# A change to a kernel

A Trainium2 kernel in raw Bass. Each change is traced through the code before it is run; then its result is given, and at the end why.

## The inputs

From the reference program:

~~~python
D_MODEL = 2048
BATCH = 1
SEQ = 256
DEPTH = 1
D_MIX = D_MODEL
HG_DK = 128
HG_DV = 128
HG_WIDTH = D_MIX // 2
HG_HEADS = HG_WIDTH // HG_DV
HG_QK = HG_HEADS * HG_DK
GDN_DK = 128
GDN_DV = 128
GDN_WIDTH = D_MIX - HG_WIDTH
GDN_HEADS = GDN_WIDTH // GDN_DV
GDN_QK = GDN_HEADS * GDN_DK
CONV_K = 4
CHUNK = 64
D_FF = 4 * D_MODEL
N_MOD = 6
EPS = 1e-6
HG_COLS = 2 * HG_QK + 2 * HG_WIDTH
GDN_CONV_CH = 2 * GDN_QK + GDN_WIDTH
GDN_COLS = GDN_CONV_CH + GDN_WIDTH + 2 * GDN_HEADS
IN_COLS = HG_COLS + GDN_COLS
HEAD_DIM = 64
Q_BLOCK = 128
RMS_EPS = 1e-6
MASK_VALUE = -1e30
ALIBI_MAX_EXP = 8.0
FOX_HEADS = 7
NSA_HEADS = 8
NSA_KV_GROUPS = 2
NSA_CMP_LEN = 32
NSA_CMP_STRIDE = 16
NSA_SEL_BLOCK = 64
NSA_TOP_N = 16
NSA_WINDOW = 512
NSA_FORCE_SCORE = 1e4
DIL_CONFIGS = ((128, 1), (512, 4), (2048, 16))
DIL_HEADS_PER_GROUP = 3
DIL_HEADS = DIL_HEADS_PER_GROUP * len(DIL_CONFIGS)
DIFF_HEADS = 4
DIFF_QK_DIM = 64
DIFF_V_DIM = 2 * DIFF_QK_DIM
NSA_KV = NSA_KV_GROUPS * HEAD_DIM
def setup_inputs(seed=0):
    out = dict(first_inputs(seed))
    for name, value in second_inputs(seed + 1).items():
        if name != "x":
            out[name + "_2"] = value
    return out
def setup_inputs(seed=0):
    import zlib
    import numpy as np
    out = dict(_drawn_inputs(seed))
    spreads = {}
    factors = {'post_mix_norm': 3.46,
     'pre_ffn_norm': 3.545,
     'post_ffn_norm': 3.823,
     'hg_norm': 4.441,
     'gdn_norm': 5.573,
     'ada_b_2': 2.953,
     'norm_mix_g_2': 8.0,
     'norm_ffn_g_2': 8.0,
     'fox_f_bias_2': 40.287,
     'nsa_cmp_pos_2': 7.829,
     'diff_lambda_2': 6.421,
     'diff_subln_g_2': 49.244,
     'final_norm_g_2': 21.22}
    for name, (base, spread) in spreads.items():
        noise = np.random.default_rng([zlib.crc32(name.encode()), seed]).standard_normal(out[name].shape)
        drawn = base * np.exp(spread * noise) if base else spread * noise
        out[name] = __import__('jax').numpy.asarray(drawn.astype(out[name].dtype))
    for name, factor in factors.items():
        out[name] = (out[name] * factor).astype(out[name].dtype)
    return out
~~~

## The kernel

This version passes the check below. Parts that the changes do not touch are left out, as marked.

~~~python
from contextlib import ExitStack
import numpy as np
import concourse.bass as bass
from concourse import mybir
ALU = mybir.AluOpType
ACT = mybir.ActivationFunctionType
AX = mybir.AxisListType
F32 = mybir.dt.float32
F32R = mybir.dt.float32r
I32 = mybir.dt.int32
P = 128
SEQ = 256
# ... lines 13 to 18 left out
TURN = 8
KG = 4
CW = 512
NT = CW // P
# ... lines 23 to 36 left out
C_POS = VEC_AT["pos"]
# ... lines 38 to 48 left out
def bcast(ap, n, axis=1):
    a = ap.unsqueeze(axis)
    return a.to_broadcast(list(a.shape[:axis]) + [n] + list(a.shape[axis + 1:]))
class Stream:
    def __init__(self, source, unit, turns, first):
        self.source, self.unit, self.turns, self.first = source, unit, turns, first
        self.groups = unit * turns
def by_columns(w, chunk0=0):
# ... lines 57 to 67 left out
    src = stream.source(i, q)
# ... lines 69 to 84 left out
def phase_setup(nc, core, t, ada):
# ... lines 86 to 88 left out
    with ExitStack() as ctx:
        x_in, vec_in, c_in, small_in, ones_done, ident_done, vec_t, c_t, x_t, x_free, made = (
            ctx.enter_context(nc.semaphore(n)) for n in
# ... lines 92 to 214 left out
FIRST_ASLOTS = 16
AGROUPS = KT // AK
# ... lines 217 to 219 left out
def add_bias(nc, core, which, chunk, chunks):
    at, n = NT * chunk, NT * chunks
    bias = (C_BADA, C_BADA2)[which] + at
    sums = ada_column(which, chunk)
    return nc.vector.tensor_tensor(core.mod[:, which, at:at + n], core.ps[:, ADA_BANK, sums:sums + n],
                                   core.cols[:, bias:bias + n], ALU.add)
class Ada:
    def __init__(self, ctx, nc, core, parts, turns, slots=ASLOTS, ring=None):
        self.slots, self.landed = slots, core.ada_landed[slots]
        self.nc, self.core, self.turns = nc, core, turns
        self.parts = [(w.rearrange("(g k p) n -> p g k n", p=P, k=AK), which, chunk0, stride)
                      for w, which, chunk0, stride in parts]
        self.per_turn = len(parts)
# ... lines 233 to 236 left out
        sb = lambda name, shape: ctx.enter_context(nc.sbuf_tensor(name, shape, F32))
        self.ring = ring if ring is not None else sb(f"ada_weights_{self.chunks0}", [P, slots, AK, CW])
        self.acc = sb(f"ada_sums_{self.chunks0}", [P, self.per_turn, 2, CW])
    def load(self, queue, i, q):
        w, _, chunk0, stride = self.parts[q // AGROUPS]
# ... lines 242 to 257 left out
    def step(self, dve, i, s):
        nc, core, n = self.nc, self.core, self.per_turn
        c, k = s // KT, s % KT
        which = self.parts[c][1]
# ... lines 262 to 268 left out
        acc = self.acc[:, c, k % 2, :]
# ... lines 270 to 281 left out
    def sum_partitions(self, pe, i):
        nc, core = self.nc, self.core
        for c, (_, which, chunk0, stride) in enumerate(self.parts):
            pe.wait_ge(core.ada_sums_ready, i * self.per_turn + (self.chunks0 + c + 1))
            for j in range(NT):
                column = i * (NT * stride) + (ada_column(which, chunk0) + j)
                ins = nc.tensor.matmul(core.ps[:, ADA_BANK, bass.ds(column, 1)], self.acc[:, c, 0, j * P:(j + 1) * P],
                                       core.ones[:, 0:1], start=True, stop=True, skip_group_check=True)
# ... lines 290 to 300 stand in the diff
    pe.wait_ge(core.landed[g % RING], 16 * (g // RING + 1))
    for k in range(KG):
        kt = KG * kg + k
# ... lines 304 to 339 left out
        ins = nc.tensor.matmul(core.ps[:, bank, 0:SEQ], core.ones[:], core.big[:, k, :],
                               start=(k == 0), stop=(k == KT - 1))
    ins.then_inc(sums_ready, 1)
def phase_norm(nc, core, gain, which=None, shift=None, scale=None, summed=False):
# ... lines 344 to 394 left out
def phase_residual_norm(nc, core, y, gain, gate):
    n0 = core.norms
    core.norms += 1
    with ExitStack() as ctx:
# ... lines 399 to 416 left out
        def _(dve):
# ... lines 418 to 425 left out
            for n in range(4):
                nc.vector.tensor_tensor(core.hT[:, 4 * n:4 * n + 4, :], y[:, 4 * n:4 * n + 4, :],
                                        bcast(rs[:], 4), ALU.mult).then_inc(scaled, 1)
# ... lines 429 to 436 left out
def phase_split_product(nc, core, name, following, chunk_steps, ada=None, ada_turns=None):
    st = core.streams[name]
    tr0, f0 = core.tiles_ready_n, list(core.claimed)
    g0, x0 = core.split_groups, core.split_phases
    chunks = len(chunk_steps)
# ... lines 442 to 447 stand in the diff
    with ExitStack() as ctx:
        with_ada = (ada_turns or st.turns) if ada else 0
        ring = None if keep_h or wide else core.hT[:].rearrange("p a b -> p (a b)").rearrange(
            "p (s k n) -> p s k n", s=ASLOTS, k=AK)
        ada = Ada(ctx, nc, core, ada, with_ada, ring=ring) if ada else None
# ... lines 453 to 458 stand in the diff
            return core.ps[:, 2 * c + nt // 2, (nt % 2) * SEQ:(nt % 2 + 1) * SEQ]
        def tile_done(eng, i, c, nt):
# ... lines 461 to 467 stand in the diff
                for nt in range(NT):
                    tile_done(eng, i, c, nt)
                    step(eng, i, NT * c + nt, acc(c, nt)).then_inc(core.free[c], 1)
# ... lines 471 to 476 left out
        def _(act):
            def high_x(n):
                if not wide:
                    tiles = slice(4 * n, 4 * n + 4)
                    nc.scalar.activation(x[:, tiles, 0, :], core.hT[:, tiles, :], ACT.Copy).then_inc(core.x_high, 1)
            def high(i, q):
# ... lines 483 to 505 stand in the diff
            turn(st.turns - 1)
            empty(act, "act", st.turns - 1, chunks - 1)
        @block.vector
        def _(dve):
            def low_x(n):
                if not wide:
                    tiles = slice(4 * n, 4 * n + 4)
                    dve.wait_ge(core.x_high, 4 * x0 + n + 1)
                    nc.vector.tensor_tensor(x[:, tiles, 1, :], core.hT[:, tiles, :], x[:, tiles, 0, :].bitcast(F32),
# ... lines 515 to 525 stand in the diff
                        ins.then_inc(core.used, 1)
                    else:
                        ins.then_inc(core.low_ready, 1 if take == 1 else KG - 1)
                    if with_sums and 0 < q < st.unit - 1:
                        n, slots, at = ada.per_turn * KT, KG * (st.unit - 2) // take, (KG * (q - 1) + k) // take
                        for s in range(n * at // slots, n * (at + 1) // slots):
                            ada.step(dve, i, s)
# ... lines 533 to 539 stand in the diff
            for n in range(1, 4):
# ... lines 541 to 551 stand in the diff
                ada.add_biases(dve)
        @block.tensor
# ... lines 554 to 569 stand in the diff
                        for nt in range(NT):
                            if first and nt % 2 == 0:
                                pe.wait_ge(core.free[c], i * NT + (f0[c] + nt + 2))
                            nc.tensor.matmul(accs[nt], w[:, held, 0, cols[nt]], xk[:, 0, :],
                                             start=(first and nt % 2 == 0), stop=False, skip_group_check=True)
                        if k < KG - take:
                            pe.wait_ge(core.low_ready, i * ((KG - 1) * st.unit) + ((KG - 1) * (g0 + q) + k + 1))
                        else:
                            pe.wait_ge(core.used, i * st.unit + (st.first + q + 1))
                        for nt in range(NT):
# ... lines 580 to 583 left out
                            if last and nt == 1:
# ... lines 585 to 593 stand in the diff
                if ring is not None:
# ... lines 595 to 602 left out
class Banks:
    COUNT = 6
    def __init__(self, ctx, nc, uses):
        self.at, self.order = {}, []
# ... lines 607 to 611 left out
        self.filled = ctx.enter_context(nc.semaphore("bank_filled"))
        self.emptied = {e: ctx.enter_context(nc.semaphore(f"bank_emptied_{e}")) for e in seen}
# ... lines 614 to 616 left out
        before = self.at[name] - self.COUNT
# ... lines 618 to 620 left out
    def wait_filled(self, eng, name):
        eng.wait_ge(self.filled, self.at[name] + 1)
MID_CHUNK, MID_CHUNKS = 16, 2
def phase_hgrn(nc, core, conv):
    big, ps = core.big, core.ps
# ... lines 626 to 853 left out
    big, ps = core.big, core.ps
# ... lines 855 to 883 left out
        rows = ctx.enter_context(nc.sbuf_tensor("gdn_rows", [HH, 6, SEQ], F32))
# ... lines 885 to 1075 left out
                    ins = nc.vector.tensor_scalar(KTOK[:, 4 * n + j, :], quad_ps(("kt", n))[:, j, :],
                                                  pc[:, 5, 4 * n + j:4 * n + j + 1], None, ALU.mult)
# ... lines 1078 to 1181 left out
HD = 64
FOX, NSA, DIL, DIFF, GROUPS = 7, 8, 9, 4, 2
N_CMP = SEQ // 16 - 1
# ... lines 1185 to 1187 left out
T_FOXQ, T_FOXK, T_NSAQ, T_CMPK, T_CMPV, T_SLCK, T_WINK, T_DILQ, T_DILK, T_DIFFQ, T_DIFFK = (
# ... lines 1189 to 1230 left out
        at, width, _ = IN_2[2 * i + q // 4]
# ... lines 1232 to 1238 left out
def attention_packs():
# ... lines 1240 to 1265 left out
        packs.append(("diff", maps, outs, None))
# ... lines 1267 to 1273 stand in the diff
        self.banks, self.order, self.at = banks, [], {}
        self.claimed, self.released = {"act": 0, "dve": 0}, {"act": 0, "dve": 0}
        self.filled = ctx.enter_context(nc.semaphore(f"{name}_filled"))
        self.emptied = {e: ctx.enter_context(nc.semaphore(f"{name}_emptied_{e}")) for e in self.claimed}
    def claim(self, pe, name, engine):
        before = len(self.order) - len(self.banks)
        if before >= 0:
            by, n = self.order[before]
            pe.wait_ge(self.emptied[by], n)
        self.claimed[engine] += 1
        self.at[name] = len(self.order)
        self.order.append((engine, self.claimed[engine]))
        return self.bank(name)
    def bank(self, name):
        return self.banks[self.at[name] % len(self.banks)]
    def wait_filled(self, eng, name):
        eng.wait_ge(self.filled, self.at[name] + 1)
        return self.bank(name)
    def releases(self, engine, name):
        self.released[engine] += 1
        assert self.order[self.at[name]] == (engine, self.released[engine])
        return self.emptied[engine]
class Pace:
    def __init__(self, programs):
        self.slot, self.programs = -1, programs
    def until(self, slot):
        while self.slot < slot:
            yield
    def at(self, slot):
        self.slot = slot
        for program in self.programs:
            next(program, None)
def phase_mixer(nc, core, mix, t):
    st = core.streams["in_2"]
    g0, x0 = core.split_groups, core.split_phases
    big, ps, tok = core.big, core.ps, tokens(core)
    chunks = [placed(pieces) for _, _, pieces in IN_2]
# ... lines 1311 to 1313 left out
    N = len(packs)
# ... lines 1315 to 1319 left out
    def row_tile(c, kt):
        return KG * (g0 + 4 * c) + kt
    with ExitStack() as ctx:
        s = {n: ctx.enter_context(nc.semaphore(n)) for n in steps}
        for_scores = Ring(ctx, nc, "scores_bank", (3, 4))
        for_turned = Ring(ctx, nc, "turned_bank", (5, 6))
        for_heads = Ring(ctx, nc, "heads_bank", (7,))
        sb = lambda name, shape, dt=F32: ctx.enter_context(nc.sbuf_tensor(name, shape, dt))
# ... lines 1328 to 1331 left out
        hid, kc = sb("cmp_hidden", [HD, 4 * N_CMP]), sb("cmp_keys", [P, N_CMP])
        sc, cst = sb("cmp_scores", [P, NSA * TT, N_CMP]), sb("cmp_stats", [P, 4, NSA * TT])
# ... lines 1334 to 1342 stand in the diff
        cmpi = PT[:, 1, PAIRED:PAIRED + TT * N_CMP].rearrange("p (t c) -> p t c", t=TT).bitcast(I32)
# ... lines 1344 to 1351 left out
        def _(pe):
            def chunk_ready(c):
                pe.wait_ge(s["evicted"], uses_before[c + 1])
            def lambda_():
                yield from pace.until(26)
                pe.wait_ge(s["lam_ready"], 1)
                bank = for_heads.claim(pe, "lambda", "dve")
# ... lines 1359 to 1381 stand in the diff
                ins.then_inc(for_turned.filled, 1)
                bank = for_turned.claim(pe, "cmp_values", "act")
                for g in range(GROUPS):
                    ins = nc.tensor.matmul(ps[0:N_CMP, bank, g * HD:(g + 1) * HD],
# ... lines 1386 to 1392 stand in the diff
                    rows = slice(g * HD, (g + 1) * HD)
                    bank = for_scores.claim(pe, ("cmp_scores", g), "dve")
                    for n in range(4 * TT):
                        ins = nc.tensor.matmul(ps[:, bank, n * N_CMP:(n + 1) * N_CMP],
                                               big[rows, T_NSAQ + n // TT, (n % TT) * P:(n % TT + 1) * P],
# ... lines 1398 to 1404 stand in the diff
                    for j in range(4):
                        ins = nc.tensor.transpose(ps[0:N_CMP, bank, j * P:(j + 1) * P], sc[:, 4 * n + j, :],
                                                  core.ident[:])
                    ins.then_inc(for_turned.filled, 1)
            def fox_gates():
                yield from pace.until(68)
                chunk_ready(C_FOXV)
                bank = for_heads.claim(pe, "fox_logits", "dve")
                for c in range(TT):
                    ins = nc.tensor.transpose(ps[0:FOX, bank, c * P:(c + 1) * P], tok[:, c, V_FOXF:V_FOXF + FOX],
                                              core.ident[:])
                ins.then_inc(for_heads.filled, 1)
                yield from pace.until(85)
                bank = for_heads.claim(pe, "fox_columns", "dve")
                pe.wait_ge(s["f_cum"], 1)
                for c in range(TT):
                    ins = nc.tensor.transpose(ps[:, bank, c * FOX:(c + 1) * FOX], frow[:, 2, c * P:(c + 1) * P],
                                              core.ident[0:FOX, 0:FOX])
                ins.then_inc(for_heads.filled, 1)
            def pack(n):
# ... lines 1425 to 1475 left out
            for c, banks in enumerate(chunks):
                chunk_width = IN_2[c][1]
                for kt in range(KT):
# ... lines 1479 to 1485 left out
                    for u, units in enumerate(banks):
# ... lines 1487 to 1489 left out
                        for j, ((kind, at, width, *_), part, col, n) in enumerate(units):
# ... lines 1491 to 1493 left out
                            else:
                                first, _ = _stationary(chunk_width, at, width)
# ... lines 1496 to 1511 left out
        def _(act):
# ... lines 1513 to 1520 left out
            def high_x(n):
                tiles = slice(4 * n, 4 * n + 4)
                nc.scalar.activation(x[:, tiles, 0, :], core.hT[:, tiles, :], ACT.Copy).then_inc(core.x_high, 1)
            def load_compress_weights():
                act.wait_ge(core.x_low, 4 * x0 + 4)
# ... lines 1526 to 1531 stand in the diff
                chunk_width = IN_2[c][1]
                act.wait_ge(core.parts_used, row_tile(c + 1, 0))
                for u, units in enumerate(chunks[c]):
                    bank = (uses_before[c] + u) % DENSE
                    for (kind, at, width, *rest), part, col, n in units:
                        if kind == "t":
                            for at, n, dst in rest[0]:
                                ins = nc.scalar.activation(tok[:, part, dst:dst + n],
                                                           ps[:, bank, col + at:col + at + n], ACT.Copy)
                        elif kind == "pair":
                            for h in range(2 * rest[0], 2 * rest[0] + 2):
                                r, g = h % 2 * HD, h // (NSA // GROUPS) * HD
                                ins = nc.scalar.activation(big[g:g + HD, T_NSAQ + h % 4, :],
                                                           ps[r:r + HD, bank, col:col + SEQ], ACT.Copy, scale=rest[1])
                        else:
                            tile, scale = rest
                            _, row = _stationary(chunk_width, at, width)
                            ins = nc.scalar.activation(big[0:width, tile, :], ps[row:row + width, bank, col:col + SEQ],
                                                       ACT.Copy, scale=scale)
                    ins.then_inc(s["evicted"], 1)
            def lambda_():
                yield from pace.until(14)
                act.wait_ge(s["lam_sums"], 1)
                nc.scalar.activation(lam[0:1, 1, 0:2], lam[0:1, 0, HD:HD + 2], ACT.Exp).then_inc(s["lam_exp"], 1)
            def compress():
                yield from pace.until(22)
# ... lines 1558 to 1571 stand in the diff
                    ins = nc.scalar.activation(kc[rows, :], ps[rows, bank, g * N_CMP:(g + 1) * N_CMP], ACT.Copy)
                ins.then_inc(for_turned.releases("act", "cmp_keys"), 1)
                bank = for_turned.wait_filled(act, "cmp_values")
                act.wait_ge(s["masks_ready"], 1)
# ... lines 1576 to 1586 stand in the diff
                    act.sem_inc(s["maps_cmp_ready"], 1)
            def fox_gates():
                yield from pace.until(77)
                act.wait_ge(s["f_z"], 1)
                a.link(act, nc.scalar.activation(frow[:, 1, :], frow[:, 1, :], ACT.Exp))
                nc.scalar.activation(frow[:, 1, :], frow[:, 1, :], ACT.Ln, bias=core.one[0:FOX, :]
                                     ).then_inc(s["f_exp"], 1)
            def pack(n):
# ... lines 1595 to 1610 left out
                for i in range(0, columns, 512):
# ... lines 1612 to 1614 left out
                    nc.scalar.activation(PT[:, b, i:i + size], ps[:, bank, 0:size], ACT.Copy
                                         ).then_inc(for_turned.releases("act", ("maps", n, i // 512)), 1)
                for u, pair in enumerate(pairs[n]):
                    yield from pace.until(start + 34 + 5 * u)
                    bank = for_heads.wait_filled(act, ("heads", n, u))
                    for y, (row, width, _) in enumerate(pair):
                        rows = slice(row % P, row % P + width)
# ... lines 1622 to 1628 stand in the diff
                    g = st.first + 4 * c + kg
# ... lines 1630 to 1633 left out
                    act.wait_ge(core.parts_used, row_tile(c, kt) - (KG - 1))
                    nc.scalar.activation(w[:, k, 0, 0:width], core.ring[:, g % RING, k, 0:width], ACT.Copy
                                         ).then_inc(core.high_ready, 1)
# ... lines 1637 to 1644 stand in the diff
            act.wait_ge(for_heads.emptied["act"], for_heads.claimed["act"])
# ... lines 1646 to 1656 left out
        def _(pool):
            nc.gpsimd.iota(disti[:, 0:P], [[-1, P]], base=0, channel_multiplier=1)
# ... lines 1659 to 1664 stand in the diff
                for c, (lo, hi) in enumerate(halves):
# ... lines 1666 to 1675 left out
        def _(dve):
# ... lines 1677 to 1682 left out
            def lambda_():
                yield from pace.until(9)
                dve.wait_ge(mix.w_in, 16 * 6)
                lv = mix.lam_rows[:].rearrange("p (a d) -> p a d", a=4)
                for n in range(2):
                    v.link(dve, nc.vector.tensor_tensor(lam[0:1, 1, 0:HD], lv[:, 2 * n, :], lv[:, 2 * n + 1, :],
                                                        ALU.mult))
                    v.link(dve, nc.vector.tensor_reduce(lam[0:1, 0, HD + n:HD + n + 1], lam[0:1, 1, 0:HD], AX.X,
                                                        ALU.add))
                dve.sem_inc(s["lam_sums"], 1)
                yield from pace.until(20)
                dve.wait_ge(s["lam_exp"], 1)
                v.link(dve, nc.vector.tensor_tensor(lam[0:1, 0, HD:HD + 1], lam[0:1, 1, 1:2], lam[0:1, 1, 0:1],
                                                    ALU.subtract))
                nc.vector.tensor_scalar(lam[0:1, 0, HD:HD + 1], lam[0:1, 0, HD:HD + 1], -LAM_INIT, None, ALU.add
                                        ).then_inc(s["lam_ready"], 1)
                yield from pace.until(31)
                bank = for_heads.wait_filled(dve, "lambda")
                nc.vector.tensor_copy(mix.neg_lam[:], ps[:, bank, 0:1]).then_inc(for_heads.releases("dve", "lambda"), 1)
            def distances():
# ... lines 1703 to 1713 left out
                nc.vector.tensor_scalar(mix.fox_mask[:], mix.dist[:, 0], 0.5 * FAR, -FAR, ALU.is_ge, ALU.mult)
# ... lines 1715 to 1731 stand in the diff
                        h, at = 4 * g + j, j * TT * N_CMP
# ... lines 1733 to 1737 left out
                    dve.sem_inc(for_scores.releases("dve", ("cmp_scores", g)), 1)
# ... lines 1739 to 1745 stand in the diff
                dve.wait_ge(s["gates_ready"], 1)
# ... lines 1747 to 1755 left out
            def fox_gates():
                yield from pace.until(73)
                bank = for_heads.wait_filled(dve, "fox_logits")
                v.link(dve, nc.vector.tensor_scalar(frow[:, 0, :], ps[0:FOX, bank, 0:SEQ], mix.fox_bias[:], None,
                                                    ALU.add))
                dve.sem_inc(for_heads.releases("dve", "fox_logits"), 1)
                v.link(dve, nc.vector.tensor_scalar(frow[:, 1, :], frow[:, 0, :], -1.0, None, ALU.mult))
                nc.vector.tensor_tensor(frow[:, 1, :], frow[:, 1, :], frow[:, 0, :], ALU.min).then_inc(s["f_z"], 1)
                yield from pace.until(82)
                dve.wait_ge(s["f_exp"], 1)
                v.link(dve, nc.vector.tensor_scalar(frow[:, 0, :], frow[:, 0, :], 0.0, None, ALU.min))
                v.link(dve, nc.vector.tensor_tensor(frow[:, 1, :], frow[:, 1, :], frow[:, 0, :], ALU.subtract))
                v.link(dve, nc.vector.memset(frow[:, 0, :], 1.0))
                nc.vector.tensor_tensor_scan(frow[:, 2, :], frow[:, 0, :], frow[:, 1, :], 0.0, ALU.mult, ALU.add
                                             ).then_inc(s["f_cum"], 1)
                yield from pace.until(90)
                bank = for_heads.wait_filled(dve, "fox_columns")
                nc.vector.tensor_copy(mix.fox_cum[:], ps[:, bank, 0:TT * FOX].rearrange("p (c h) -> p c h", c=TT)
                                      ).then_inc(for_heads.releases("dve", "fox_columns"), 1)
# ... lines 1775 to 1850 left out
def mixer_memory(nc, core, ctx):
    mix = Core()
    sb = lambda name, shape: ctx.enter_context(nc.sbuf_tensor(name, shape, F32))
    mix.W1 = core.hT[:].rearrange("p a b -> p (a b)").rearrange("p (a l o) -> p a l o", a=2, l=32)
    mix.dist, mix.fox_mask = sb("distances", [P, 4, PAIRED]), sb("fox_mask", [P, PAIRED])
    mix.dist_cmp, mix.valid_cmp = sb("dist_cmp", [P, TT, N_CMP]), sb("valid_cmp", [P, TT, N_CMP])
    mix.fox_cum, mix.gates = sb("fox_cum", [P, TT, FOX]), sb("nsa_gates", [P, TT, 3 * NSA])
    mix.neg_lam, mix.fox_bias = sb("neg_lambda", [P, 1]), sb("fox_bias", [FOX, 1])
    mix.lam_rows = sb("lambda_rows", [1, 4 * HD])
    mix.W2 = sb("cmp_w2", [HD, 2, 2 * HD])
    mix.VC = sb("cmp_values", [16, 3 * HD])
    mix.w_in = ctx.enter_context(nc.semaphore("small_weights_in"))
    return mix
def build(nc, t, out):
    with ExitStack() as ctx:
        core = Core()
        sb = lambda name, shape, dt=F32: ctx.enter_context(nc.sbuf_tensor(name, shape, dt))
        sem = lambda name: ctx.enter_context(nc.semaphore(name))
        core.ps = ctx.enter_context(nc.psum_tensor("accumulators", [P, 8, 512], F32))
        core.xT = sb("x_t", [P, KT, SEQ])
        core.hT = sb("h_t", [P, KT, SEQ])
        core.big = sb("wide", [P, 64, SEQ])
        core.ring = sb("weights", [P, RING, KG, CW])
        core.cols = sb("small_vectors", [P, N_VEC])
        core.mod = sb("modulation", [P, 2, NMOD])
        core.c_act = sb("c_act", [P, 2 * KT])
        core.aff = sb("affine", [P, 1, KT])
        core.ident, core.ones = (sb(n, [P, P]) for n in ("ident", "ones"))
        core.pick = sb("pick", [HH, HH, P])
        core.eps, core.one = sb("eps", [P, 1]), sb("one", [P, 1])
        core.used = sem("weights_used")
        core.landed = [sem(f"weights_landed_{s}") for s in range(RING)]
        core.free = [sem("low_accumulators_free"), sem("high_accumulators_free")]
        core.tile_ready, core.relu_steps = sem("tile_ready"), sem("relu_steps")
        core.act, core.dve, core.pool = (Chain(sem(f"{n}_steps")) for n in ("scalar", "vector", "pool"))
        core.x_high, core.x_low, core.high_ready, core.low_ready, core.parts_used = (
            sem(n) for n in ("x_high_ready", "x_low_ready", "high_ready", "low_ready", "parts_used"))
        core.split_groups, core.split_phases = 0, 0
        core.tiles_ready_n, core.claimed = 0, [0, 0]
        core.ada_chunks, core.norms = 0, 0
        core.norm_sems = [sem(n) for n in ("squares_ready", "sums_ready", "mean_ready", "root_ready", "scaled")]
        core.ada_landed = {n: [sem(f"ada_landed_{n}_{s}") for s in range(n)] for n in (ASLOTS, FIRST_ASLOTS)}
        core.ada_landed_n = {ASLOTS: 0, FIRST_ASLOTS: 0}
        core.ada_steps, core.ada_sums_ready, core.ada_sums_taken = (
            sem(f"ada_{n}") for n in ("steps", "sums_ready", "sums_taken"))
        core.streams, at = {}, 0
        w_ff2 = t["w_ff2"][0].rearrange("(g k p) n -> p g k n", p=P, k=KG)
        w_down = t["ffn_w_down_2"][0].rearrange("(g k p) n -> p g k n", p=P, k=KG)
        gate, up = (t[n][0].rearrange("(g k p) n -> p g k n", p=P, k=KG) for n in ("ffn_w_gate_2", "ffn_w_up_2"))
        w_ada, w_ada_2 = t["w_ada"][0], t["ada_w_2"][0]
        mid = w_ada.rearrange("(g k p) n -> p g k n", p=P, k=KG)
        for name, source, unit, turns in (
                ("in_1", by_columns(t["w_in"][0]), TURN, 8),
# ... lines 1904 to 1915 stand in the diff
            return lambda eng, i, tile, acc: nc.scalar.activation(
                dst[:, bass.ds(i * (2 * NT) + tile, 1), :], acc.unsqueeze(1), ACT.Copy)
# ... lines 1918 to 1924 left out
        def square_relu(eng, i, tile, acc):
# ... lines 1926 to 1933 stand in the diff
        for_mixing = lambda name, shape: mixing.enter_context(nc.sbuf_tensor(name, shape, F32))
        core.lb = for_mixing("lower_bounds", [P, 2, HH])
        core.incl, core.strict = (for_mixing(n, [P, P]) for n in ("incl", "strict"))
        core.up_mask, core.low_mask = (for_mixing(n, [P, len(LEVELS), P]) for n in ("up_mask", "low_mask"))
        core.keep = for_mixing("keep", [P, SEQ])
        core.gates = for_mixing("gates", [HH, 4 * SEQ])
        core.gdn_cols = for_mixing("gdn_cols", [HH, 4])
        core.w_gates = for_mixing("w_gates", [P, KT, 2 * HH])
        with ExitStack() as first:
            ada = Ada(first, nc, core, [(w_ada, 0, 0, 2), (w_ada, 0, 1, 2)], 4, FIRST_ASLOTS)
            phase_setup(nc, core, t, ada)
            phase_ada_first(nc, core, ada)
        phase_norm(nc, core, C_PREMIX, 0, 0, KT, summed=True)
        phase_split_product(nc, core, "in_1", "ada_mid", on("act", into(core.big)), ada=[(w_ada, 0, 8, 1)])
        with nc.sbuf_tensor("convolved", [P, 3 * HH, SEQ], F32) as conv:
            phase_hgrn(nc, core, conv)
# ... lines 1950 to 1961 stand in the diff
# ... lines 1962 to 1986 left out
~~~

## The check

Each version is built for the chip and then run in the instruction-level simulator with its race detector on. The run must end, and the outputs must be finite and agree with the reference within bounds. A version can fail by a data race, a semaphore race, a deadlock, NaN or inf, wrong values, a read of memory that it has not written, or a refusal by the build. The simulator fills memory that was never written with NaN and refuses most reads of bytes that still belong to an earlier tile.

## Change 1, to the kernel above

~~~diff
--- before.py
+++ after.py
@@ -290,11 +290,9 @@
             ins.then_inc(core.ada_sums_taken, 1)
     def add_biases(self, dve):
         dve.wait_ge(self.core.ada_sums_taken, self.chunks0 + self.turns * self.per_turn + 1)
-        if self.per_turn > 1 and self.parts[0][1] == self.parts[1][1]:
-            add_bias(self.nc, self.core, self.parts[0][1], self.parts[0][2], self.turns * self.per_turn)
-        else:
-            for _, which, chunk0, _ in self.parts:
-                add_bias(self.nc, self.core, which, chunk0, self.turns)
+        for _, which, chunk0, stride in self.parts:
+            for i in range(self.turns):
+                add_bias(self.nc, self.core, which, chunk0 + i * stride, 1)
 def ada_group(nc, core, pe, name, which, chunk0, n):
     g = core.streams[name].first + n
     kg, column = n % 4, ada_column(which, chunk0 + n // 4)
@@ -442,6 +440,8 @@
     per_chunk = st.unit // chunks
     tiles_per_turn = KG * st.unit
     wide = per_chunk > 4
+    halves_of = lambda q: (q % 2, q // 2) if wide else (q // per_chunk, q % per_chunk)
+    last_group = [st.unit - 2, st.unit - 1] if wide else [per_chunk - 1, 2 * per_chunk - 1]
     keep_h = name == "in_1"
     depth = KG if keep_h else 2 * KG
     take = depth // KG
@@ -453,6 +453,14 @@
         x = ctx.enter_context(nc.sbuf_tensor(f"h_parts_{g0}", [P, depth if wide else KT, 2, SEQ], F32R))
         w = ctx.enter_context(nc.sbuf_tensor(f"weight_parts_{g0}", [P, depth, 2, CW], F32R))
         block = ctx.enter_context(nc.Block())
+        def loop(eng, first, end):
+            if wide:
+                yield from range(first, end)
+            elif first < end:
+                with eng.Fori(first, end) as i:
+                    yield i
+        def x_slot(i, kt):
+            return (i * (KG * st.unit // 2) + kt) % depth if wide else kt
         def row_tile(i, q, k):
             return i * tiles_per_turn + (KG * (g0 + q) + k)
         def acc(c, nt):
@@ -461,7 +469,7 @@
             if nt < 2:
                 eng.wait_ge(core.tile_ready, i * chunks + (tr0 + c + 1))
             else:
-                eng.wait_ge(core.parts_used, row_tile(i, per_chunk * (c + 1), 0))
+                eng.wait_ge(core.parts_used, row_tile(i, last_group[c] + 1, 0))
         def empty(eng, which, i, c):
             on, step = chunk_steps[c]
             if on == which:
@@ -483,23 +491,25 @@
                 fills = st.unit // RING
                 act.wait_ge(core.landed[q % RING], i * (16 * fills) + 16 * ((st.first + q) // RING + 1))
                 for k in range(0, KG, take):
-                    held, kt = (KG * q + k) % depth, KG * (q % per_chunk) + k
+                    c, group = halves_of(q)
+                    held, kt = (KG * q + k) % depth, KG * group + k
                     if g0 or KG * q + k >= depth or not isinstance(i, int):
                         act.wait_ge(core.parts_used, row_tile(i, q, k) + (take - depth))
-                    if wide:
-                        nc.scalar.activation(x[:, held:held + take, 0, :], core.big[:, kt:kt + take, :], ACT.Copy)
+                    if wide and c == 0:
+                        at = slice(x_slot(i, kt), x_slot(i, kt) + take)
+                        nc.scalar.activation(x[:, at, 0, :], core.big[:, kt:kt + take, :], ACT.Copy)
                     nc.scalar.activation(w[:, held:held + take, 0, :], core.ring[:, q % RING, k:k + take, :], ACT.Copy
                                          ).then_inc(core.high_ready, take)
             def turn(i):
                 for q in range(1, st.unit):
                     high(i, q)
-                    if q == per_chunk:
+                    if q == last_group[0] + 1:
                         empty(act, "act", i, 0)
             high_x(0)
             high(0, 0)
             for n in range(1, 4):
                 high_x(n)
-            with act.Fori(0, st.turns - 1) as i:
+            for i in loop(act, 0, st.turns - 1):
                 turn(i)
                 high(i + 1, 0)
                 empty(act, "act", i, chunks - 1)
@@ -515,11 +525,13 @@
                                             ALU.subtract).then_inc(core.x_low, 1)
             def low(i, q, with_sums):
                 for k in range(0, KG, take):
-                    held, kt = (KG * q + k) % depth, KG * (q % per_chunk) + k
+                    c, group = halves_of(q)
+                    held, kt = (KG * q + k) % depth, KG * group + k
                     dve.wait_ge(core.high_ready, row_tile(i, q, k) + take)
-                    if wide:
-                        nc.vector.tensor_tensor(x[:, held:held + take, 1, :], core.big[:, kt:kt + take, :],
-                                                x[:, held:held + take, 0, :].bitcast(F32), ALU.subtract)
+                    if wide and c == 0:
+                        at = slice(x_slot(i, kt), x_slot(i, kt) + take)
+                        nc.vector.tensor_tensor(x[:, at, 1, :], core.big[:, kt:kt + take, :],
+                                                x[:, at, 0, :].bitcast(F32), ALU.subtract)
                     ins = nc.vector.tensor_tensor(w[:, held:held + take, 1, :], core.ring[:, q % RING, k:k + take, :],
                                                   w[:, held:held + take, 0, :].bitcast(F32), ALU.subtract)
                     if k + take == KG:
@@ -533,7 +545,7 @@
             def turn(i, with_sums):
                 for q in range(1, st.unit):
                     low(i, q, with_sums)
-                    if q == per_chunk:
+                    if q == last_group[0] + 1:
                         empty(dve, "dve", i, 0)
             low_x(0)
             low(0, 0, False)
@@ -541,11 +553,10 @@
                 low_x(n)
             last = st.turns - 1
             for first_turn, end_turn, with_sums in ((0, min(with_ada, last), True), (with_ada, last, False)):
-                if first_turn < end_turn:
-                    with dve.Fori(first_turn, end_turn) as i:
-                        turn(i, with_sums)
-                        low(i + 1, 0, False)
-                        empty(dve, "dve", i, chunks - 1)
+                for i in loop(dve, first_turn, end_turn):
+                    turn(i, with_sums)
+                    low(i + 1, 0, False)
+                    empty(dve, "dve", i, chunks - 1)
             turn(last, with_ada == st.turns)
             empty(dve, "dve", last, chunks - 1)
             if ada:
@@ -554,16 +565,16 @@
         def _(pe):
             def turn(i, with_sums):
                 for q in range(st.unit):
-                    c = q // per_chunk
+                    c, group = halves_of(q)
                     if with_sums and q == st.unit - 1:
                         ada.sum_partitions(pe, i)
                     for k in range(KG):
-                        kt = KG * (q % per_chunk) + k
+                        kt = KG * group + k
                         accs = [acc(c, nt) for nt in range(NT)]
-                        first, last = kt == 0, kt == KG * per_chunk - 1
+                        first, last = kt == 0, q == last_group[c] and k == KG - 1
                         cols = [slice(nt * P, (nt + 1) * P) for nt in range(NT)]
                         held = (KG * q + k) % depth
-                        xk = x[:, held if wide else kt]
+                        xk = x[:, x_slot(i, kt)]
                         if not wide and c == 0 and k == 0:
                             pe.wait_ge(core.x_low, 4 * x0 + q + 1)
                         pe.wait_ge(core.high_ready, row_tile(i, q, k) + 1)
@@ -585,9 +596,8 @@
                                 ins.then_inc(core.tile_ready, 1)
                         ins.then_inc(core.parts_used, 1)
             for first_turn, end_turn, with_sums in ((0, with_ada, True), (with_ada, st.turns, False)):
-                if first_turn < end_turn:
-                    with pe.Fori(first_turn, end_turn) as i:
-                        turn(i, with_sums)
+                for i in loop(pe, first_turn, end_turn):
+                    turn(i, with_sums)
         if ada:
             @block.gpsimd
             def _(pool):
@@ -1267,7 +1277,7 @@
     return packs
 PACK_QK = {"nsa": C_NSAQ, "fox": C_FOXK, "dil": C_DILKV, "diff": C_DIFFK}
 PACK_V = {"nsa": C_NSAV, "fox": C_FOXV, "dil": C_DILV, "diff": C_DIFFV1}
-PACK_SLOTS = [66, 79, 92, 105, 118, 131, 148, 160, 172, 196, 205]
+PACK_SLOTS = [68, 81, 94, 107, 120, 133, 148, 160, 172, 196, 205]
 LAST_SLOT = 264
 class Ring:
     def __init__(self, ctx, nc, name, banks):
@@ -1334,9 +1344,9 @@
         stats = sb("stats", [P, 2, 6, 4, TT])
         lam = sb("lambda_parts", [1, 2, HD + 2])
         spare = big[:, T_FOXROW:T_FOXROW + 15, :]
-        PTC = spare[0:16, 0:NSA, :]
-        blk = spare[:, 8:12, :].rearrange("p a b -> p (a b)")[:, 0:2 * 32 * N_CMP].rearrange(
-            "p (a l c) -> p a l c", a=2, l=32)
+        PTC = big[0:16, T_DIFFQ:T_DIFFQ + NSA, :]
+        blk = spare[:, 0:8, :].rearrange("p a b -> p (a b)")[:, 0:4 * 32 * N_CMP].rearrange(
+            "p (a l c) -> p a l c", a=2, l=32, c=2 * N_CMP)
         frow = spare[0:FOX, 12:15, :]
         disti, odd = PT[:, 0, 0:PAIRED].bitcast(I32), PT[:, 0, PAIRED:2 * PAIRED].bitcast(I32)
         far = PT[:, 1, 0:PAIRED]
@@ -1359,23 +1369,21 @@
                 nc.tensor.matmul(ps[:, bank, 0:1], core.ones[0:1, :], lam[0:1, 0, HD:HD + 1], start=True, stop=True
                                  ).then_inc(for_heads.filled, 1)
             def compress():
-                yield from pace.until(41)
+                yield from pace.until(40)
                 pe.wait_ge(mix.w_in, 16 * 10)
                 pe.wait_ge(s["blocks_ready"], 2)
-                for g in range(GROUPS):
-                    bank = for_scores.claim(pe, ("hidden", g), "act")
-                    for a in range(2):
-                        rows, at = slice(g * HD, (g + 1) * HD), (2 * a + g) * N_CMP
-                        for l in range(32):
-                            ins = nc.tensor.matmul(ps[0:HD, bank, at:at + N_CMP], mix.W1[rows, a, l, :],
-                                                   blk[rows, a, l, :], start=(l == 0), stop=(l == 31))
-                        if a == 0:
+                bank = for_scores.claim(pe, "hidden", "act")
+                for a in range(2):
+                    at = 2 * a * N_CMP
+                    for l in range(32):
+                        ins = nc.tensor.matmul(ps[0:HD, bank, at:at + 2 * N_CMP], mix.W1[:, a, l, :], blk[:, a, l, :],
+                                               start=(l == 0), stop=(l == 31))
+                        if l % 6 == 5:
                             yield
-                    ins.then_inc(for_scores.filled, 1)
-                    yield
-                yield from pace.until(54)
+                ins.then_inc(for_scores.filled, 1)
+                yield from pace.until(58)
                 bank = for_turned.claim(pe, "cmp_keys", "act")
-                pe.wait_ge(for_scores.emptied["act"], 2)
+                pe.wait_ge(for_scores.emptied["act"], 1)
                 for g in range(GROUPS):
                     ins = nc.tensor.matmul(ps[:, bank, g * N_CMP:(g + 1) * N_CMP], mix.W2[0:HD, 0, :],
                                            hid[:, g * N_CMP:(g + 1) * N_CMP], start=True, stop=True)
@@ -1386,7 +1394,7 @@
                                            hid[:, (2 + g) * N_CMP:(3 + g) * N_CMP], mix.W2[0:HD, 1, 0:HD],
                                            start=True, stop=True)
                 ins.then_inc(for_turned.filled, 1)
-                yield from pace.until(62)
+                yield from pace.until(66)
                 chunk_ready(C_NSAQ)
                 pe.wait_ge(s["kv_taken"], 1)
                 for g in range(GROUPS):
@@ -1398,7 +1406,7 @@
                                                kc[rows, :], start=True, stop=True)
                     ins.then_inc(for_scores.filled, 1)
                 for n in range(4):
-                    yield from pace.until(78 + 5 * (n // 2))
+                    yield from pace.until(81 + 4 * (n // 2))
                     if n == 0:
                         pe.wait_ge(s["p_ready_cmp"], 1)
                     bank = for_turned.claim(pe, ("cmp_maps", n), "act")
@@ -1526,6 +1534,7 @@
                 for g in range(GROUPS):
                     rows = slice(g * HD, (g + 1) * HD)
                     for n in range(2):
+                        yield from pace.until(18 + 5 * (2 * g + n))
                         src = t["nsa_cmp_w1_2"][0, n].rearrange("(l d) o -> d l o", d=HD)
                         act.dma_start(mix.W1[rows, n], src).then_inc(mix.w_in, 16)
             def empty(c):
@@ -1558,14 +1567,11 @@
                 act.wait_ge(s["evicted"], uses_before[C_NSAV + 1])
                 nc.scalar.activation(mix.gates[:], tok[:, :, V_GATE:V_GATE + 3 * NSA], ACT.Sigmoid
                                      ).then_inc(s["gates_ready"], 1)
-                yield from pace.until(50)
-                hid_g = hid[:].rearrange("p (a g c) -> p a g c", a=2, g=2)
-                for g in range(GROUPS):
-                    bank = for_scores.wait_filled(act, ("hidden", g))
-                    nc.scalar.activation(hid_g[:, :, g, :], ps[0:HD, bank, 0:4 * N_CMP].rearrange(
-                        "p (a g c) -> p a g c", a=2, g=2)[:, :, g, :], ACT.Gelu_apprx_tanh
-                    ).then_inc(for_scores.releases("act", ("hidden", g)), 1)
-                yield from pace.until(58)
+                yield from pace.until(54)
+                bank = for_scores.wait_filled(act, "hidden")
+                nc.scalar.activation(hid[:], ps[0:HD, bank, 0:4 * N_CMP], ACT.Gelu_apprx_tanh
+                                     ).then_inc(for_scores.releases("act", "hidden"), 1)
+                yield from pace.until(62)
                 bank = for_turned.wait_filled(act, "cmp_keys")
                 for g in range(GROUPS):
                     rows = slice(g * HD, (g + 1) * HD)
@@ -1576,11 +1582,11 @@
                 a.link(act, nc.scalar.activation(mix.VC[0:N_CMP, HD:3 * HD], ps[0:N_CMP, bank, 0:2 * HD], ACT.Copy))
                 act.sem_inc(for_turned.releases("act", "cmp_values"), 1)
                 act.sem_inc(s["kv_taken"], 1)
-                yield from pace.until(70)
+                yield from pace.until(74)
                 act.wait_ge(s["sc_diff"], 1)
                 nc.scalar.activation(sc[:], sc[:], ACT.Exp).then_inc(s["sc_exp"], 1)
                 for n in range(4):
-                    yield from pace.until(82 + 5 * (n // 2))
+                    yield from pace.until(84 + 4 * (n // 2))
                     bank = for_turned.wait_filled(act, ("cmp_maps", n))
                     a.link(act, nc.scalar.activation(PTC[0:N_CMP, 2 * n:2 * n + 2, :], ps[0:N_CMP, bank, :], ACT.Copy))
                     act.sem_inc(for_turned.releases("act", ("cmp_maps", n)), 1)
@@ -1622,7 +1628,7 @@
                         ins = nc.scalar.activation(core.hT[rows, row // P, :], ps[rows, bank, y * SEQ:(y + 1) * SEQ],
                                                    ACT.Copy)
                     ins.then_inc(for_heads.releases("act", ("heads", n, u)), 1)
-            pace = Pace([lambda_(), compress(), fox_gates()] + [pack(n) for n in range(N)])
+            pace = Pace([lambda_(), load_compress_weights(), compress(), fox_gates()] + [pack(n) for n in range(N)])
             for c, (_, width, _) in enumerate(IN_2):
                 for kt in range(KT):
                     kg, k = kt // KG, kt % KG
@@ -1637,8 +1643,6 @@
                     if c and kt == KG - 1:
                         empty(c - 1)
                     pace.at(KT * c + kt)
-                if c == 0:
-                    load_compress_weights()
             empty(len(IN_2) - 1)
             for slot in range(SLOTS, LAST_SLOT):
                 pace.at(slot)
@@ -1659,6 +1663,7 @@
             nc.gpsimd.iota(disti[:, P:PAIRED], [[-1, SEQ]], base=P, channel_multiplier=1)
             nc.gpsimd.iota(cmpi, [[P, TT], [-16, N_CMP]], base=-31, channel_multiplier=1).then_inc(s["iota_done"], 1)
             core.pool.link(pool, nc.gpsimd.memset(far, FAR))
+            nc.gpsimd.memset(blk, 0.0)
             nc.gpsimd.memset(mix.VC[:], 0.0).then_inc(s["masks_ready"], 1)
             pool.wait_ge(s["dist_f"], 1)
             for n in range(4):
@@ -1715,17 +1720,22 @@
                 v.link(dve, nc.vector.tensor_copy(mix.dist_cmp[:], mix.valid_cmp[:]))
                 v.link(dve, nc.vector.tensor_scalar(mix.valid_cmp[:], mix.dist_cmp[:], 0.5 * FAR, None, ALU.is_lt))
             def compress():
-                yield from pace.until(37)
+                yield from pace.until(36)
                 dve.wait_ge(s["evicted"], uses_before[C_CMP + 1])
+                dve.wait_ge(s["masks_ready"], 1)
                 for n, tile in enumerate((T_CMPK, T_CMPV)):
-                    src = big[:, tile, :].rearrange("p (c l) -> p l c", l=16)
-                    for r in range(2):
-                        pos = core.cols[:, C_POS + 32 * n + 16 * r:C_POS + 32 * n + 16 * r + 16]
-                        ins = nc.vector.tensor_tensor(blk[:, n, 16 * r:16 * r + 16, :], src[:, :, r:r + N_CMP],
-                                                      bcast(pos, N_CMP, 2), ALU.add)
+                    for g in range(GROUPS):
+                        rows = slice(g * HD, (g + 1) * HD)
+                        src = big[rows, tile, :].rearrange("p (c l) -> p l c", l=16)
+                        for r in range(2):
+                            at = slice(16 * r, 16 * r + 16)
+                            pos = core.cols[rows, C_POS + 32 * n + 16 * r:C_POS + 32 * n + 16 * r + 16]
+                            ins = nc.vector.tensor_tensor(blk[rows, n, at, g * N_CMP:(g + 1) * N_CMP],
+                                                          src[:, :, r:r + N_CMP], bcast(pos, N_CMP, 2), ALU.add)
+                        if g == 0:
+                            yield
                     ins.then_inc(s["blocks_ready"], 1)
-                    yield
-                yield from pace.until(66)
+                yield from pace.until(70)
                 for g in range(GROUPS):
                     bank = for_scores.wait_filled(dve, ("cmp_scores", g))
                     for j in range(4):
@@ -1739,7 +1749,7 @@
                 v.link(dve, nc.vector.tensor_reduce(cst[:, 0, :], sc[:], AX.X, ALU.max))
                 nc.vector.tensor_tensor(sc[:], sc[:], bcast(cst[:, 0, :], N_CMP, 2), ALU.subtract
                                         ).then_inc(s["sc_diff"], 1)
-                yield from pace.until(74)
+                yield from pace.until(77)
                 dve.wait_ge(s["sc_exp"], 1)
                 v.link(dve, nc.vector.tensor_reduce(cst[:, 1, :], sc[:], AX.X, ALU.add))
                 v.link(dve, nc.vector.reciprocal(cst[:, 1, :], cst[:, 1, :]))
@@ -1904,12 +1914,12 @@
                 ("ada_mid", lambda i, q: mid[:, q, :, bass.ds((i + MID_CHUNK) * CW, CW)], 4, MID_CHUNKS),
                 ("out_1", by_columns(t["w_out"][0]), TURN, 2),
                 ("ff_1", by_columns(t["w_ff1"][0]), TURN, 8),
-                ("ff_2", lambda i, q: w_ff2[:, q, :, bass.ds(i * CW, CW)], 2 * TURN, 4),
+                ("ff_2", lambda i, q: w_ff2[:, q // 2, :, bass.ds((i * 2 + q % 2) * CW, CW)], 4 * TURN, 2),
                 ("in_2", in_2_source(t["w_in_2"][0]), TURN, 7),
                 ("out_2", by_columns(t["w_out_2"][0]), TURN, 2),
                 ("gate_up", lambda i, q: gate[:, q, :, bass.ds(i * CW, CW)] if q < 4 else
                  up[:, q - 4, :, bass.ds((i * 2) * (CW // 2), CW)], TURN, 11),
-                ("down", lambda i, q: w_down[:, q % 11, :, bass.ds((i * 2 + q // 11) * CW, CW)], 22, 2)):
+                ("down", lambda i, q: w_down[:, q // 2, :, bass.ds((i * 2 + q % 2) * CW, CW)], 22, 2)):
             core.streams[name] = Stream(source, unit, turns, at)
             at += unit * turns
         def into(dst):
@@ -1926,8 +1936,6 @@
             nc.scalar.activation(acc, acc, ACT.Relu).then_inc(core.relu_steps, 1)
             eng.wait_ge(core.relu_steps, i * (2 * NT) + (tile + 1))
             return nc.scalar.activation(core.big[:, bass.ds(i * (2 * NT) + tile, 1), :], acc.unsqueeze(1), ACT.Square)
-        def ff2_tile(eng, i, tile, acc):
-            return nc.scalar.activation(core.hT[:, bass.ds(i * NT + tile, 1), :], acc.unsqueeze(1), ACT.Copy)
         def on(engine, step):
             return [(engine, step)] * 2
         mixing = ctx.enter_context(ExitStack())
@@ -1950,12 +1958,13 @@
             phase_gdn(nc, core, conv)
         mixing.close()
         phase_split_product(nc, core, "out_1", "ff_1", on("act", into(core.big[:, KT:2 * KT, :])),
-                            ada=[(w_ada, 0, 18, 1)])
+                            ada=[(w_ada, 0, 18, 1), (w_ada_2, 1, 8, 1)])
         phase_residual_norm(nc, core, core.big[:, KT:2 * KT, :], C_POSTMIX, 2 * KT)
         phase_norm(nc, core, C_PREFFN, 0, 3 * KT, 4 * KT, summed=True)
         phase_split_product(nc, core, "ff_1", "ff_2", on("act", square_relu), ada=[(w_ada_2, 1, 0, 1)])
-        phase_split_product(nc, core, "ff_2", "in_2", [("act", ff2_tile)],
-                            ada=[(w_ada, 0, 20, 1), (w_ada_2, 1, 8, 1), (w_ada_2, 1, 12, 1)])
+        phase_split_product(nc, core, "ff_2", "in_2", on("act", into(core.hT)),
+                            ada=[(w_ada, 0, 20, 2), (w_ada, 0, 21, 2), (w_ada_2, 1, 10, 2), (w_ada_2, 1, 11, 2),
+                                 (w_ada_2, 1, 14, 1)])
         phase_residual_norm(nc, core, core.hT, C_POSTFFN, 5 * KT)
         phase_norm(nc, core, C_MIX2, 1, 0, KT, summed=True)
         with ExitStack() as mix_ctx:
~~~

### Trace

1. Hunks in order.
- `add_biases`: one `add_bias` per chunk, column `chunk0 + i * stride`.
- `phase_split_product`: wide streams interleave the two chunks (`q % 2, q // 2`). Touches `x` slots, `last_group`, `parts_used` targets, `start`/`last` flags, and unrolled loops.
- `PACK_SLOTS` moves six starts.
- `PTC` moves to `big[0:16, T_DIFFQ...]`; `blk` grows to `[P, 2, 32, 30]` in `spare[:, 0:8]`.
- PE `compress`: one "hidden" bank, contraction over 128 rows, new slots.
- ACT `load_compress_weights` gains `pace.until(18 + ...)`, joins the `Pace` list, and loses its call after chunk 0. `compress` on ACT reads one hidden bank.
- Pool: `memset(blk, 0.0)`. DVE: block-diagonal writes of `blk`.
- Streams `ff_2` (unit 32, 2 turns) and `down` reordered. Ada parts move between `out_1` and `ff_2`; `ff_2` is emptied by `into(core.hT)`.

2. Are all modulation chunks still made and biased? `out_1` has 2 turns: w_ada 18, 19 and w_ada_2 8, 9. `ff_2` has 2 turns: w_ada 20, 22 and 21, 23; w_ada_2 10, 12 and 11, 13, then 14, 15. Former `ff_2` with 4 turns gave 20..23, 8..11 and 12..15. The set is equal. Sums go to `i * (NT * stride) + ada_column(which, chunk0)`, which is the column `add_bias` reads for `chunk0 + i * stride`.

3. Ada steps in `ff_2`: n = 5*16 = 80, slots = 4*30//2 = 60, last `at` = 59, ending at step 80. In `out_1`: n = 32, slots = 12, last end 32. Every step is issued before `sum_partitions` at `q == st.unit - 1`.

4. Wide `x` slots. `ff_2`: depth 8, `x_slot = (64i + kt) % 8`. Groups 0 and 1 take slots 0..3 and 4..7, and group 2 (q = 4) returns to 0. ACT at q = 4, k = 0 waits for `row_tile + 2 - 8`, ten tiles past the turn base, while the last reader of group 0 is q = 1, tile 7. Ordered. `down`: turn 1 starts at 44 % 8 = 4, and turn 0 ended with group 10 in slots 0..3, so the alternation continues. DVE writes the low half after `high_ready`, which follows the same ACT wait. The c = 1 products reuse x after the c = 0 waits on `low_ready` or `used`.

5. Accumulators. q = 0 starts banks 0 and 1; q = 1 starts banks 2 and 3. The groups open together are in different banks, so `start` clears nothing foreign; the Trainium skill's PSUM page puts that clearing within one bank. `last` falls on q = 30 for c = 0 and q = 31 for c = 1, matching `last_group`. `empty(..., 0)` follows `high(i, 31)`, and for its accumulators PE at turn 1, q = 0 waits only for that. `empty(..., 1)` follows `high(i + 1, 0)`, before PE needs banks 2 and 3 at q = 1. No cycle.

6. Output placement: `dst` index is 8i + 4c + nt, with source column chunk `i * 2 + q % 2`. Turn 0 gives tiles 0..7 and turn 1 gives 8..15. Agreed, and likewise for `down`.

7. Space in `ff_2`: `acc` grows 12288 to 20480 bytes. Known parts: xT 16384, hT 16384, big 65536, x 16384, w 32768, ada ring 16384 (equal to the hT view), acc 20480. The weight ring is 8192 times `RING`, whose line is left out along with `N_VEC`. The total cannot be formed, so this stays a small risk.

8. Compression arithmetic. `blk` is 4*32*15 = 1920 of 2048 columns. Rows g fill columns g*15..g*15+14 and the rest is zero, so the full 128-row product separates the groups. Output at `2 * a * N_CMP` has order (a, g, c), as the `cmp_keys` reader `hid[:, g * N_CMP...]` and the values reader `(2 + g)` expect. The memset precedes the Pool instruction that increments `masks_ready`, and DVE now waits for that. DVE operands share start rows 0 or 64. Each core finishes its blk share before its VC share, so the later completion covers both.

9. `PTC` against the diff tiles: the later evictors of DIFFQ are ACT copies. ACT first takes nsa heads through `for_heads.wait_filled`, if those packs come first; the pack order and its lines are left out.

10. When does `load_compress_weights` first run? It is a generator now, and its first line is `act.wait_ge(core.x_low, 4 * x0 + 4)`. The first `pace.until(18 ...)` comes only later, inside the loops. `Pace.at(0)` calls `next` on every program, so ACT issues this wait at slot 0, after tile (c = 0, kt = 0). Before the change it came after all 16 tiles of chunk 0.

11. Can `x_low` reach `4 * x0 + 4` with ACT stopped there? All four `high_x(n)` would have to be issued before it. By line numbers, `pace = Pace(...)` is 1625, the `for c` and `for kt` lines are 1626 and 1627, `kg, k` is 1628 and `g = ...` is 1629. Lines 1634 to 1644 are printed and call no `high_x`. No call stands between the function definitions and the loop either. The calls therefore sit in unseen lines 1630 to 1633, inside the kt loop, together with the `landed` wait. Four lines fit a `high_x(kg)` at each k = 0 beside a guarded `landed` wait. Its text is not seen.

12. With that spacing, slot 0 has issued only `high_x(0)`, so `x_high` is 4*x0 + 1. DVE's later `low_x` calls need up to 4*x0 + 4, which ACT would issue at kt = 4, 8 and 12. ACT is stopped at kt = 0 waiting for DVE, and DVE waits for ACT. PE also starves for `high_ready` of tile 1, indirectly, through DVE. Even with all `high_x` issued at kt = 0, DVE must issue all four `low_x` before it waits for tile 1's `high_ready`; its loop is left out. ACT is one in-order stream, so nothing passes the blocked wait.

13. Remaining pacing: PE's hidden matmuls yield ten times from slot 40, ending near 50, and ACT reads at 54. The single "hidden" claim matches `emptied["act"]` at 1. DMA completions for W1 still total four, all before slot 40, and satisfy `16 * 10` as before. No further cycle shows.

14. Weighing: the product reordering, ada split and block-diagonal compression close. The unpaced `x_low` wait at slot 0 would stop ACT before it supplies what the wait needs, on every schedule, unless the hidden lines front-load both `high_x` and `low_x`. Space in `ff_2` is a lesser risk. The forecast is a deadlock in the mixer.

Verdict before the run: it deadlocks (chance of passing: 35 in 100).

### Result

The version deadlocked.

~~~text
DeadlockException: Deadlock detected!
simulate(): machine quiescent with 52 timeline(s) still parked — deadlock:
  core 0 I-12152: parked on SemWait { wait: SyncWait { sync_type: semaphore, id: 100, ant_name: Some("weights_used"), wait_mode: sem_ge_imm, wait_value: Some(217), wait_reg: None }, receive_overhead_ns: 0 }
  core 0 I-12277: parked on SemWait { wait: SyncWait { sync_type: semaphore, id: 113, ant_name: Some("low_ready"), wait_mode: sem_ge_imm, wait_value: Some(626), wait_reg: None }, receive_overhead_ns: 29 }
~~~

## Trying a fix

Steps 10 to 12 found it: `low_ready` 626 is 3 * 208 + 2, tile 1 of `in_2`; `weights_used` 217 is 216 + 1, its first group. Only two of 52 parked waits are printed. The `x_low` wait needs pacing past chunk 0; the other printed generators pace first.

~~~diff
--- before.py
+++ after.py
@@ -1531,4 +1531,5 @@
                 nc.scalar.activation(x[:, tiles, 0, :], core.hT[:, tiles, :], ACT.Copy).then_inc(core.x_high, 1)
             def load_compress_weights():
+                yield from pace.until(18)
                 act.wait_ge(core.x_low, 4 * x0 + 4)
                 for g in range(GROUPS):
~~~

At slot 18 ACT has finished chunk 0, after which this wait stood before the change, so the `high_x` calls behind `x_low` are issued. The four loads still follow the wait and `lam_sums`, and precede slot 40. The patch adds no count or space. What the deadlock may hide is later: `PTC` over the diff tiles, with unseen pack lines, and the unlinked `blk` memset. These are moderate risks. Chance of passing: 85 in 100.

The patched version passed the check.

The pass confirms that pacing the wait removes the deadlock; it does not prove each hunk alone, and the patched version was not run on a chip. The patch cures the cycle and keeps the change: the first load was already paced to slot 18, so no overlap that the change asked for is given up. The total of 208 and the place of the `high_x` calls rest on left-out lines. The `x_low` wait is not one of the two waits that the message prints; the pass of this one-line patch is what ties the deadlock to it.

## Why change 1 failed

A generator's lines before its first `yield` run at its first `next`, whatever slot a later `pace.until` names: this follows from the code's `Pace.at`. ACT's queue is strict FIFO, as the Trainium skill's PSUM page states, so later instructions cannot pass the wait. Among these, by step 11's elimination over left-out lines, are `high_x` calls whose output DVE's `low_x` needs before it raises `x_low`. Before the change, the call after chunk 0's sixteen tiles protected it. A chip would hang too, since the same wait blocks the same queue (not run).

The trace in hindsight. The forecast was right. Step 10 decided it: the generator's first `next` issues the `x_low` wait at slot 0. Step 11 places the `high_x` calls in the tile loop by elimination; their spacing in step 12, "ACT would issue at kt = 4, 8 and 12", is a guess about left-out lines. Step 12's "PE also starves for `high_ready` of tile 1" is not shown by the message, whose two printed waits are on `weights_used` and `low_ready`. The result settles step 7's space doubt, since the kernel was built and ran. Step 9's doubt about `PTC` against the diff tiles is closed by the patched version's pass, for the simulator only.

To carry over. When a call on an in-order engine becomes a paced generator, check every wait before its first yield: it is issued at the first slot, and what must satisfy it may depend, directly or through another engine, on that same engine's later instructions.
